# A change to a kernel

A Trainium2 kernel in raw Bass for eight cores. Each change is traced through the code before it is run; then its result is given, and at the end why.

## The inputs

From the reference program:

~~~python
D_MODEL = 1024
BATCH = 1
SEQ = 2048
DEPTH = 1
CONV_WIDTH = D_MODEL
CONV_K = 3
MLA_HEADS = 8
QK_NOPE = 128
QK_ROPE = 64
V_HEAD = 128
Q_LORA = 384
KV_LORA = 256
MLA_WIDTH = MLA_HEADS * V_HEAD
ROPE_THETA = 10000.0
Q_BLOCK = 128
EPS = 1e-6
_SEGMENTS = [CONV_WIDTH, CONV_WIDTH, CONV_WIDTH, CONV_WIDTH,
             Q_LORA, KV_LORA, QK_ROPE, MLA_WIDTH,
             D_MODEL, D_MODEL]
N_IN = int(sum(_SEGMENTS))
SPLIT_POINTS = [int(v) for v in np.cumsum(_SEGMENTS)[:-1]]
kernel_name = "hybrid_conv_mla_gated_merge"
_drawn_inputs = setup_inputs
def setup_inputs(seed: int = 0) -> dict:
    key = jax.random.key(seed)
    ks = jax.random.split(key, 20)
    f32 = jnp.float32
    def w(k, shape, fan_in):
        return jax.random.normal(k, shape, f32) * (fan_in ** -0.5)
    def gain(k, shape):
        return 1.0 + 0.01 * jax.random.normal(k, shape, f32)
    x = jax.random.normal(ks[0], (BATCH, SEQ, D_MODEL), f32)
    c = jax.random.normal(ks[1], (BATCH, D_MODEL), f32)
    positions = jnp.broadcast_to(jnp.arange(SEQ, dtype=jnp.int32)[None, :], (BATCH, SEQ))
    return {
        "x": x,
        "c": c,
        "positions": positions,
        "w_ada": w(ks[2], (DEPTH, D_MODEL, 3 * D_MODEL), D_MODEL) * 0.1,
        "b_ada": 0.01 * jax.random.normal(ks[3], (DEPTH, 3 * D_MODEL), f32),
        "g_pre": gain(ks[4], (DEPTH, D_MODEL)),
        "w_in": w(ks[5], (DEPTH, D_MODEL, N_IN), D_MODEL),
        "conv_w": w(ks[6], (DEPTH, CONV_K, CONV_WIDTH), CONV_K),
        "w_conv_out": w(ks[7], (DEPTH, CONV_WIDTH, D_MODEL), CONV_WIDTH),
        "g_q": gain(ks[8], (DEPTH, Q_LORA)),
        "w_uq": w(ks[9], (DEPTH, Q_LORA, MLA_HEADS * (QK_NOPE + QK_ROPE)), Q_LORA),
        "g_kv": gain(ks[10], (DEPTH, KV_LORA)),
        "w_ukv": w(ks[11], (DEPTH, KV_LORA, MLA_HEADS * (QK_NOPE + V_HEAD)), KV_LORA),
        "w_mla_out": w(ks[12], (DEPTH, MLA_WIDTH, D_MODEL), MLA_WIDTH),
        "w_out": w(ks[13], (DEPTH, D_MODEL, D_MODEL), D_MODEL),
        "g_post": gain(ks[14], (DEPTH, D_MODEL)),
    }
def setup_inputs(seed=0):
    import zlib
    import numpy as np
    out = dict(_drawn_inputs(seed))
    spreads = {}
    factors = {'b_ada': 5.474,
     'g_pre': 8.0,
     'g_q': 22.993,
     'w_uq': 6.15,
     'g_kv': 24.445,
     'w_ukv': 3.416,
     'w_mla_out': 3.444,
     'g_post': 64.0}
    for name, (base, spread) in spreads.items():
        noise = np.random.default_rng([zlib.crc32(name.encode()), seed]).standard_normal(out[name].shape)
        drawn = base * np.exp(spread * noise) if base else spread * noise
        out[name] = __import__('jax').numpy.asarray(drawn.astype(out[name].dtype))
    for name, factor in factors.items():
        out[name] = (out[name] * factor).astype(out[name].dtype)
    return out
~~~

## The kernel

This version passes the check below. Parts that the changes do not touch are left out, as marked.

~~~python
from contextlib import ExitStack
import numpy as np
import concourse.bass as bass
from concourse import mybir
CORES = 8
P = 128
SEQ, D = 2048, 1024
KD = D // P
SB = SEQ // P
RUN = P // CORES
OWN = SB * RUN
TB = OWN // P
CONV_K = 3
PAD = CONV_K - 1
HALO = SB * PAD
EXT = OWN + HALO
EXT_AT = [*range(0, EXT - P, P), EXT - P]
HEADS, NOPE, ROPE, VD = 8, 128, 64, 128
HALF = ROPE // 2
Q_LORA, KV_LORA = 384, 256
KQ, KL = Q_LORA // P, KV_LORA // P
KVW = KV_LORA + ROPE
EPS = 1e-6
ROPE_THETA = 10000.0
SCALE = float((NOPE + ROPE) ** -0.5)
MASKED = -3.0e38
CH = 512
# ... lines 28 to 31 left out
ACT = mybir.ActivationFunctionType
ALU = mybir.AluOpType
AX = mybir.AxisListType
C_BADA = 0
C_GPRE = C_BADA + 3 * KD
C_GQ = C_GPRE + KD
C_CONV = C_GQ + KQ
C_GPOST = C_CONV + CONV_K * KD
C_ROW = C_GPOST + KD
N_CST = C_ROW + 1
ROUND = 12582912.0
def _parts(x, bits, n):
    out = []
    for _ in range(n - 1):
        e = np.floor(np.log2(x))
        step = 2.0 ** (e - bits + 1)
        p = np.floor(x / step) * step
        out.append(float(p))
        x = x - p
    return out + [float(np.float32(x))]
TWO_PI = _parts(2.0 * np.pi, 8, 5)
TURN_STEPS = 2 + len(TWO_PI)
TAB_STEPS = 2 + 2 * (2 + len(TWO_PI)) + 1
TABLE = SB + TB
RAW = 4
RING, RING_F = 3, 5
AHEAD = 2
UNITS = []
TILES = []
FIRST = 5
START = FIRST + RING
ADA_RAW = 7
R_BANK, R_AT = FIRST - 1, 128
GKV_IN, HMASK_IN, INVF_IN = (D, KV_LORA), (D + KV_LORA, HALO), (D + KV_LORA + HALO, HALF)
ROWS = D + KV_LORA + HALO + HALF
START_LOADS = [({"x": "xt", "s": "scale", "t": "shift", "k": "kw", "o": "xo"}[w[0]], int(w[1:])) for w in
               ("s0 k0 x0 x1 s1 s2 x2 s3 x3 s4 k1 s5 x4 s6 x5 s7 x6 t0 t1 x7 t2 o0 o1 x8 t3 t4 x9 t5 t6 x10 t7 x11").split()]
def start_products():
    at = START_LOADS.index
    when = {(n, k): max(at(("xt", n)), at(("scale", k)) + 1, at(("kw", 2 * k // KD))) for n in range(FIRST) for k in range(KD)}
    return sorted(when, key=lambda p: (when[p], p[0], p[1]))
START_PRODUCTS = start_products()
START_FIRST, START_LAST = {}, {}
# ... lines 75 to 77 left out
EXTRA = {}
W_TILES = []
def _unit(kind, i, tile=None):
    if tile is not None and tile not in W_TILES:
        W_TILES.append(tile)
        TILES.append(tile)
    UNITS.append((kind, i, W_TILES.index(tile) if tile is not None else None))
def _behind(*work):
    EXTRA.setdefault(len(UNITS) - 1, []).append(work)
# ... lines 87 to 128 left out
    for pair in range(HEADS // 2):
# ... lines 130 to 138 left out
        if pair in (0, 2):
# ... lines 140 to 167 left out
M_A_BEHIND, GATE_B_BEHIND = ("w1", KQ + 7 * KD + 1), ("w1", KQ + 6 * KD + 5)
POS_BEHIND = ("xt", SB - 3)
TAB_UNITS = range(SB - 5, SB)
W_FINAL = len(W_TILES)
# ... lines 172 to 174 left out
UNIT_AT = {(kind, i): n for n, (kind, i, _) in enumerate(UNITS)}
TILE_AT = {t: s for s, t in enumerate(TILES)}
W_AT = {t: j for j, t in enumerate(W_TILES)}
LAST_USE = {}
for _n, (_, _, _j) in enumerate(UNITS):
    if _j is not None:
        LAST_USE[_j] = _n
N_UNITS = len(UNITS)
DEEP = 2 * RAW
DEEP_TO = TILE_AT[("w1", KQ + 5 * KD + 2)]
RAW_PLACE, RAW_TURN, RAW_BEFORE = {}, {}, {}
_held, _turn = {}, [0] * DEEP
for _s in range(FIRST, len(TILES)):
    _p = (_s - FIRST) % (DEEP if _s < DEEP_TO else RAW)
    RAW_PLACE[_s], RAW_TURN[_s], RAW_BEFORE[_s] = _p, _turn[_p], _held.get(_p)
    _held[_p] = _s
    _turn[_p] += 1
DEEP_LAST = max(W_AT[TILES[_s]] for _s in range(FIRST, DEEP_TO) if RAW_PLACE[_s] >= RAW and TILES[_s] in W_AT)
ROTARY = {}
for _kind, _i, _ in UNITS:
    if _kind == "qr":
        ROTARY[_i] = len(ROTARY)
def tile_width(t):
    kind = t[0]
    if kind in ("uq", "qr"):
        return 2 * Q_LORA
    return 1024
def latent_columns(i):
    n = ROPE if i == KL else P
    return slice(i * P, i * P + n), slice(i * D, i * D + KD * n), n
OL_PAIRS = [[], [0], [1], [2, 3]]
OL_EARLY = SB - 2
F_EARLY = 2
A_UNITS = [[0, 1, 2, 3], [4, 5], [6, 7]] + [[b] for b in range(8, SB)]
EXP_AHEAD = 2
CHUNKS, GROUPS = [], []
for _blocks in A_UNITS:
    _ch, _keys, _off = [], [], 0
# ... lines 213 to 220 left out
CHUNK_N, BANK_USE = {}, {}
_uses = [0] * 4
for _ch in CHUNKS:
    for _b, _c, _bank, _, _ in _ch:
        CHUNK_N[_b, _c] = len(CHUNK_N)
        BANK_USE[_b, _c] = (_bank, _uses[_bank])
        _uses[_bank] += 1
SCORE_USES = list(_uses)
SEGMENTS = {}
BLOCK_END = {}
for _u, _g in enumerate(GROUPS):
    for _i, _keys in enumerate(_g):
        for _b, _, _ in _keys:
# ... lines 234 to 236 left out
GROUP_N = {}
# ... lines 238 to 240 left out
GROUP_END = [max(s for (u, i, _), s in SEGMENTS.items() if GROUP_N[u, i] == n) for n in range(len(GROUP_N))]
def attention_steps():
    steps = [("scores", -1, i) for i in range(len(CHUNKS[0]))]
    late = []
# ... lines 245 to 247 left out
        late = []
# ... lines 249 to 262 left out
STEPS = attention_steps()
TURNS = {s[0:1] + s[1:]: n for n, s in enumerate(x for x in STEPS if x[0] in ("turn", "out"))}
P_LAST = {}
for _s, _n in TURNS.items():
    if _s[0] == "turn":
        P_LAST[_s[1]] = max(P_LAST.get(_s[1], 0), _n)
def build(nc, xo, xtok, pos, cst, crow, gkv, invf, hmask, wada, xall, xt, w1, kvw, uq, qr, uk, uv, mo, wo, out):
    with ExitStack() as ctx:
        sem = lambda name: ctx.enter_context(nc.semaphore(name))
        sems = lambda name, n: [sem(f"{name}{i}") for i in range(n)]
        psum = ctx.enter_context(nc.psum_tensor("psum", [P, 8, CH], F32))
        base = (nc.sbuf_base + 63) // 64 * 64
        def at(name, kib, shape, dt=F32):
            return nc.alloc_sbuf_tensor_at(name, [P] + list(shape), dt, offset=base + int(kib * 1024))
# ... lines 277 to 295 left out
        k_gain = at("k_gain", 2.59375, [KL])
# ... lines 297 to 300 left out
        top = at("top", 7.8125, [SB])
        neg_max = at("neg_max", 7.875, [SB])
        total = at("total", 7.9375, [SB])
        inverse = at("inverse", 8, [SB])
        R = 13.5625
        raw_a = at("raw", R, [RAW, 1024])
        R += 16
        w_hi = at("w_hi", R, [RING, 1024], F32R)
        w_lo = at("w_lo", R + 12, [RING, 1024], F32R)
        q_lat = at("q_lat", R + 24, [KQ, OWN])
        junk_l = at("junk_l", R + 27, [KV_LORA])
        rt_k = at("rt_k", R + 24, [4, 4, HALF])
        probs = at("probs", R, [2, SEQ])
# ... lines 314 to 323 left out
        zgate = at("zgate", R, [KD, OWN])
        ada_raw = [at(f"ada_raw{n}", R + kib, [D]) for n, kib in enumerate((-4, 0, 4, 56, 60, 64, 70 + 74))]
        R += 8
        raw_b = at("raw_b", R, [RAW, 1024])
        qd_hi = at("qd_hi", R, [HEADS, OWN], F32R)
        qd_lo = at("qd_lo", R + 8, [HEADS, OWN], F32R)
        o_lat = at("o_lat", R, [KL, HEADS, SB, RUN])
        R += 16
        x_raw = [at(f"x_raw{n}", R + 4 * n, [1024]) for n in range(4)]
        h_hi = at("h_hi", R, [KD, EXT], F32R)
        h_lo = at("h_lo", R + 9, [KD, EXT], F32R)
        kw_lo = at("kw_lo", R + 18, [KD, KVW], F32R)
        v_t = at("v_t", R + 18, [2, EXT])
# ... lines 337 to 379 left out
        kT_hi = at("kT_hi", R, [KL, SEQ], F32R)
        kT_lo = at("kT_lo", R + 16, [KL, SEQ], F32R)
        kn_hi = at("kn_hi", R + 32, [SB, KV_LORA], F32R)
        kn_lo = at("kn_lo", R + 48, [SB, KV_LORA], F32R)
        kr_hi = at("kr_hi", R + 64, [SEQ], F32R)
        kr_lo = at("kr_lo", R + 72, [SEQ], F32R)
        ol_hi = at("ol_hi", R, [KL, HEADS, OWN], F32R)
        ol_lo = at("ol_lo", R + 16, [KL, HEADS, OWN], F32R)
        o_g = at("o_g", R + 32, [HEADS, OWN])
        o_hi = at("o_hi", R + 40, [HEADS, OWN], F32R)
        o_lo = at("o_lo", R + 48, [HEADS, OWN], F32R)
        m_hi = at("m_hi", R + 56, [KD, OWN], F32R)
        m_lo = at("m_lo", R + 64, [KD, OWN], F32R)
        m_a2 = at("m_a2", R + 72, [KD, OWN])
        e_t = at("e_t", R + 32, [HEADS, OWN])
        sq_o = at("sq_o", R, [2, CH])
        m_a_d = nc.dram_tensor("m_a_d", (P, KD, OWN), F32)
        gate_b_d = nc.dram_tensor("gate_b_d", (P, KD, OWN), F32)
        cst_in = sem("cst_in")
        crow_in = sem("crow_in")
        row_in = sem("row_in")
        kw_scaled = sem("kw_scaled")
        lat_a = sem("lat_a")
        rope_a = sem("rope_a")
        xo_in = sems("xo_in", 2)
        x_in = sems("x_in", FIRST)
        pos_in = sem("pos_in")
        raw_in = sems("raw_in", DEEP)
        ada_in = sems("ada_in", ADA_RAW)
        ma_out = sem("ma_out")
        gb_out = sem("gb_out")
        ma_in = sem("ma_in")
        gb_in = sem("gb_in")
        xtok_in = sem("xtok_in")
# ... lines 414 to 464 left out
        s_full = sem("s_full")
# ... lines 466 to 469 left out
        t_free = sems("t_free", 2)
        pt_hi_r = sem("pt_hi_r")
        pv_done = sem("pv_done")
        iv_step = sem("iv_step")
        acc_free = sem("acc_free")
        ol_hi_r = sem("ol_hi_r")
        ol_lo_r = sem("ol_lo_r")
        f_full = sem("f_full")
        f_free = sems("f_free", 8)
        og_hi_r = sem("og_hi_r")
        og_lo_r = sem("og_lo_r")
        m_ready = sem("m_ready")
        m_hi_r = sem("m_hi_r")
# ... lines 483 to 490 left out
        def bank(n):
            return psum[:, n % 8, :]
        def wait_free(eng, n):
            eng.wait_ge(p_free[n % 8], n // 8 + 1)
        def free(ins, n):
            ins.then_inc(p_free[n % 8], 1)
        def unit(*key):
            return UNIT_AT[key]
        def w_split(j):
            if j < W_FINAL:
                slot = (j - FIRST) % RING
                return w_hi[:, slot, :], w_lo[:, slot, :]
            f = j - W_FINAL
            return f_hi[:, f % RING_F, :], f_lo[:, f % RING_F, :]
        def w_buffer_free(eng, j):
            f = j - W_FINAL - RING_F
            if j < START:
                return
            if j < W_FINAL:
                eng.wait_ge(p_full, LAST_USE[j - RING] + 1)
            elif f < 0:
                eng.wait_ge(s_full, len(CHUNK_N))
            elif f < 2:
                eng.wait_ge(f_full, (f + 1) * HEADS // 2)
            elif f < 2 + KD:
                eng.wait_ge(f_full, HEADS + f - 1)
            else:
                eng.wait_ge(wo_used, f - 2 - KD + 1)
        def raw_tile(s):
            place = RAW_PLACE[s]
            return raw_a[:, place, :] if place < RAW else raw_b[:, place - RAW, :]
        def tile_in(eng, t):
            if t[0] == "ada":
                eng.wait_ge(ada_in[t[1] % ADA_RAW], 16 * (t[1] // ADA_RAW + 1))
                return ada_raw[t[1] % ADA_RAW][:]
            s = TILE_AT[t]
            eng.wait_ge(raw_in[RAW_PLACE[s]], 16 * (RAW_TURN[s] + 1))
            return raw_tile(s)[:, 0:tile_width(t)]
        def stop_at(n):
            for m in range(n, -1, -1):
                if UNITS[m][2] is not None:
                    return TILE_AT[W_TILES[min(UNITS[m][2] + AHEAD, W_FINAL - 1)]]
        ACT_UNITS = {}
        for n, (kind, i, _) in enumerate(UNITS):
            if kind in ("v", "z", "zz", "kt", "q", "qrt", "qt"):
                ACT_UNITS[n] = len(ACT_UNITS) + 1
        def key_columns(k):
            half = 2 * D
            two = kw_raw[:, 0:half].rearrange("p (a k n) -> p a k n", a=KL, k=KD)[:, :, k, :]
            rope = kw_raw[:, half + k * ROPE:half + (k + 1) * ROPE]
            return (two, kw_s[:, k, 0:KV_LORA].rearrange("p (a n) -> p a n", a=KL)), (rope, kw_s[:, k, KV_LORA:])
        @blk.sync
        def _(sp):
            def load_ada(i):
                if i >= ADA_RAW:
                    sp.wait_ge(ada_done, i - ADA_RAW + 1)
                column = 2 * (i % KD) + (1 if i < KD else 0)
                sp.dma_start(ada_raw[i % ADA_RAW][:], wada[column]).then_inc(ada_in[i % ADA_RAW], 16)
            source = {"gate": wada, "stat": xall, "w1": w1, "xt": xt, "uq": uq, "qr": qr,
                      "uk": uk, "uv": uv, "mo": mo, "wo": wo}
            def load(s):
# ... lines 552 to 556 left out
                if RAW_BEFORE[s] is not None:
                    before = TILES[RAW_BEFORE[s]]
                    if before[0] == "gate":
                        sp.wait_ge(gate_done, before[1] + 1)
                    elif before[0] == "stat":
                        sp.wait_ge(stat_done, before[1] + 1)
                    else:
                        sp.wait_ge(wlo, W_AT[before] - FIRST + 1)
                n = {"gate": 2 * KD + i}.get(kind, i)
                sp.dma_start(raw_tile(s)[:, 0:tile_width(t)], source[kind][n]).then_inc(raw_in[place], 16)
            def load_rows():
                for row, (first, n) in ((gkv, GKV_IN), (hmask, HMASK_IN), (invf, INVF_IN)):
                    sp.dma_start(rows_in[0:1, first:first + n], row).then_inc(row_in, 16)
            def load_start(t):
                kind, i = t
                if kind in ("scale", "shift"):
                    load_ada(i + (KD if kind == "shift" else 0))
                elif kind == "kw":
                    for part in range(KL + 1):
                        _, part_i, width = latent_columns(part)
                        first = part_i.start + i * KD // 2 * width
                        cols = slice(first, first + KD // 2 * width)
                        sp.dma_start(kw_raw[:, cols], kvw[:, cols]).then_inc(kw_in[i], 16)
                elif kind == "xo":
                    rows = slice(i * KD // 2, (i + 1) * KD // 2)
# ... lines 582 to 591 left out
            for s, t in enumerate(TILES):
# ... lines 593 to 595 left out
                if t == POS_BEHIND:
                    sp.wait_ge(kw_lo_r, KD)
                    sp.wait_ge(p_full, FIRST)
                    sp.dma_start(pos_i[:], pos).then_inc(pos_in, 16)
                if t == M_A_BEHIND:
# ... lines 601 to 607 left out
                if t == ("mo", 1):
                    sp.wait_ge(s_full, len(CHUNK_N))
                    sp.wait_ge(ma_out, 16)
                    sp.dma_start(m_a2[:], m_a_d.ap()).then_inc(ma_in, 16)
                    sp.wait_ge(t_full, P_LAST[len(A_UNITS) - 2] + 1)
                    sp.wait_ge(gb_out, 16)
                    sp.dma_start(gate_b2[:], gate_b_d.ap()).then_inc(gb_in, 16)
                if t == ("wo", 1):
                    sp.wait_ge(t_full, P_LAST[len(A_UNITS) - 1] + 1)
                    sp.dma_start(x_own[:], xtok.rearrange("b p n -> p b n")).then_inc(xtok_in, 16)
            for tb in range(TB):
                for f in range(2):
                    sp.wait_ge(o_done, 2 * tb + f + 1)
                    sp.dma_start(out[tb, :, f * CH:(f + 1) * CH], o_fin[:, tb, f * CH:(f + 1) * CH]).then_inc(out_done, 16)
            sp.wait_ge(out_done, 16 * 2 * TB)
        def subtract(eng, out_, x, hi):
            return eng.tensor_tensor(out_, x, hi.bitcast(F32), ALU.subtract)
        def latents(heads, late):
            blocks = slice(OL_EARLY, SB) if late else slice(0, OL_EARLY)
            cols = slice(blocks.start * RUN, blocks.stop * RUN)
            return (o_lat[:, :, heads, blocks].rearrange("p a h b r -> p a h (b r)"),
                    ol_hi[:, :, heads, cols], ol_lo[:, :, heads, cols])
        def latents_low(eng, heads, part, signal):
            x, hi, lo = latents(heads, part == HEADS // 2)
            eng.wait_ge(ol_hi_r, part + 1)
            subtract(eng, lo, x, hi).then_inc(signal, 1)
        def two_heads(pair):
            return slice(2 * pair, 2 * pair + 2)
        def turned_rows(tb, half):
            return qr_s[:, 8 * tb:8 * tb + 8, 4 * half:4 * half + 4, :].rearrange("p b h r -> p b (h r)")
        def pair_rows(qt, a, pair):
            return qt[:, a, :, two_heads(pair), :].rearrange("p b h r -> p b (h r)")
        @blk.gpsimd
        def _(pool):
# ... lines 642 to 648 left out
            pool.iota(iota_f[:], pattern=[[1, P]], base=0, channel_multiplier=0,
                      allow_small_or_imprecise_dtypes=True).then_inc(ready, 1)
            def key_level():
                pool.wait_ge(st_step, 5)
                wait_free(pool, unit("kvb", KL))
                pool.tensor_tensor(lat_r[:], lat_r[:], r_tok[:].unsqueeze(2).to_broadcast([P, SB, ROPE]), ALU.mult)\
                    .then_inc(rope_a, 1)
                pool.wait_ge(rope_a, 1)
                pool.tensor_tensor(lat_r[:], lat_r[:], kv_bias[:, KV_LORA:].unsqueeze(1).to_broadcast([P, SB, ROPE]), ALU.add)\
                    .then_inc(rope_a, 1)
                pool.wait_ge(rope_a, 2)
# ... lines 660 to 680 left out
            def h_low(k):
                pool.wait_ge(hhi_ready, k + 1)
                subtract(pool, h_lo[:, k, :], h_f[:, k, :], h_hi[:, k, :]).then_inc(hlo_ready, 1)
# ... lines 684 to 689 left out
        def _(act):
# ... lines 691 to 695 left out
            def prepare(t):
                kind, i = t
                if kind == "stat":
                    x = tile_in(act, t)
                    act.activation(x, x, ACT.Square, accum_out=x_ss[:, i:i + 1]).then_inc(stat_done, 1)
                elif t in W_AT:
                    j = W_AT[t]
                    x = tile_in(act, t)
                    w_buffer_free(act, j)
                    act.activation(w_split(j)[0][:, 0:tile_width(t)], x, ACT.Copy).then_inc(whi, 1)
            def key_weight(k):
                act.wait_ge(kw_in[2 * k // KD], 48)
                act.wait_ge(col_step, k + 2)
                for raw, scaled in key_columns(k):
                    ins = act.activation(scaled, raw, ACT.Copy, scale=a_col[:, k:k + 1])
                ins.then_inc(kw_scaled, 1)
                act.wait_ge(kw_scaled, k + 1)
                act.activation(kw_hi[:, k, :], kw_s[:, k, :], ACT.Copy).then_inc(kw_hi_r, 1)
            def latent_out(b):
                act.wait_ge(p_full, b + 1)
                act.activation(lat[:, b, :], bank(b)[:, 0:KV_LORA], ACT.Copy)
                free(act.activation(lat_r[:, b, :], bank(b)[:, KV_LORA:KVW], ACT.Copy), b)
            def own_rows(first):
                act.wait_ge(xr_ready, 1 + first // (KD // 2))
                act.wait_ge(col_step, KD + 2)
                for k in range(first, first + 2):
                    act.activation(h_f[:, k, :], h_f[:, k, :], ACT.Identity, bias=ada[:, k:k + 1],
                                   scale=a_col[:, k:k + 1]).then_inc(hf_ready, 1)
                    act.wait_ge(hf_ready, k + 1)
                    act.activation(h_hi[:, k, :], h_f[:, k, :], ACT.Copy).then_inc(hhi_ready, 1)
# ... lines 726 to 741 left out
            def y_high(i):
                act.wait_ge(y_ready, i + 1)
                act.activation(y_hi[:, i, :], y_t[:, i % 2, :], ACT.Copy).then_inc(yhi_r, 1)
# ... lines 745 to 763 left out
            for n, (kind, i, _) in enumerate(UNITS):
# ... lines 765 to 826 left out
                elif kind == "kt":
# ... lines 828 to 830 left out
                    act.wait_ge(p_full, n + 1)
                    act.activation(dst, bank(n), ACT.Copy).then_inc(u_act, 1)
                elif kind == "q":
                    act.wait_ge(p_full, n + 1)
                    if i == 0:
                        act.wait_ge(wlo, DEEP_LAST - FIRST + 1)
                    act.activation(qd_hi[:, two_heads(i), :], bank(n).rearrange("p (h t) -> p h t", h=2), ACT.Copy).then_inc(u_act, 1)
                elif kind == "qrt":
                    tb, half = i
                    act.wait_ge(p_full, n + 1)
                    act.activation(turned_rows(tb, half), bank(n).rearrange("p (b n) -> p b n", b=8), ACT.Copy).then_inc(u_act, 1)
                elif kind == "qt":
                    pair, a = i
# ... lines 844 to 846 left out
                    act.activation(pair_rows(qt_hi, a, pair), bank(n).rearrange("p (b n) -> p b n", b=SB),
                                   ACT.Copy, scale=k_gain[:, a:a + 1]).then_inc(u_act, 1)
                for work in EXTRA.get(n, []):
                    key_extra(*work)
            def exponentials(u, first, end):
                for b, c, s_bank, off, w in CHUNKS[u][first:end]:
                    if c == 0:
                        act.wait_ge(nm_ready, b + 1)
                    if off == 0 and u >= 2:
                        act.wait_ge(t_full, P_LAST[u - 2] + 1)
                    act.activation(probs[:, u % 2, off:off + w], psum[:, s_bank, 0:w], ACT.Exp,
                                   bias=neg_max[:, b:b + 1], scale=SCALE,
                                   accum_out=row_sum[:, b, c:c + 1]).then_inc(s_free[s_bank], 1)
            exponentials(0, 0, len(CHUNKS[0]))
            for what, u, i in STEPS:
                if what == "turn":
                    k, g = TURNS[what, u, i], GROUP_N[u, i]
                    w = P * len(GROUPS[u][i])
                    act.wait_ge(t_full, k + 1)
                    if g >= 3:
                        act.wait_ge(pv_done, GROUP_END[g - 3] + 1)
                    act.activation(pt_hi[:, g % 3, 0:w], psum[:, 4 + k % 2, 0:w], ACT.Copy).then_inc(pt_hi_r, 1)
                    if len(A_UNITS[u]) == 1:
                        exponentials(u, i + EXP_AHEAD, i + EXP_AHEAD + 1)
                    if u == len(A_UNITS) - 1:
                        act.wait_ge(s_full, len(CHUNK_N))
                        early = TURNS["out", u - 1, OL_EARLY - 1]
                        act.wait_ge(t_free[early % 2], early // 2 + 1)
                        for pair in OL_PAIRS[i]:
                            x, hi, _ = latents(two_heads(pair), False)
                            act.activation(hi, x, ACT.Copy).then_inc(ol_hi_r, 1)
                        if i == HEADS // 2 - 1:
                            for f in range(F_EARLY):
                                prepare(W_TILES[W_FINAL + f])
                elif what == "out":
                    k = TURNS[what, u, i]
                    act.wait_ge(t_full, k + 1)
                    for a in range(KL):
                        ins = act.activation(o_lat[:, a, :, i, :],
                                             psum[:, 4 + k % 2, a * P:(a + 1) * P].rearrange("p (h r) -> p h r", r=RUN),
                                             ACT.Copy, scale=k_gain[:, a:a + 1])
                    ins.then_inc(t_free[k % 2], 1)
                elif what == "softmax" and u + 1 < len(A_UNITS):
                    exponentials(u + 1, 0, EXP_AHEAD if len(A_UNITS[u + 1]) == 1 else len(CHUNKS[u + 1]))
            act.wait_ge(pv_done, len(SEGMENTS))
            act.wait_ge(t_free[(len(TURNS) - 1) % 2], (len(TURNS) + 1) // 2)
            x, hi, _ = latents(slice(0, HEADS), True)
            act.activation(hi, x, ACT.Copy).then_inc(ol_hi_r, 1)
            for f in range(F_EARLY, 4):
                prepare(W_TILES[W_FINAL + f])
            for h in range(HEADS):
                act.wait_ge(f_free[h % 4], h // 4 + 1)
                act.activation(o_hi[:, h, :], o_g[:, h, :], ACT.Copy).then_inc(og_hi_r, 1)
            prepare(W_TILES[W_FINAL + 4])
            for n in range(KD):
                prepare(W_TILES[W_FINAL + RING_F + n])
                act.wait_ge(m_ready, n + 1)
                act.activation(m_hi[:, n, :], m_a2[:, n, :], ACT.Copy).then_inc(m_hi_r, 1)
            for j in range(W_FINAL + RING_F + KD, len(W_TILES)):
                prepare(W_TILES[j])
            act.activation(o_t[:, 0, 3:4], ones[:, 0:1], ACT.Sqrt)
            for tb in range(TB):
                for f in range(2):
                    q = 2 * tb + f
                    act.wait_ge(o_full, q + 1)
                    if q >= 2:
                        act.wait_ge(o_sq_r, q - 1)
                    act.activation(sq_o[:, f, :], psum[:, q, :], ACT.Square, accum_out=o_ss[:, tb, f:f + 1]).then_inc(o_sq_r, 1)
                act.wait_ge(o_step, 6 * tb + 2)
                act.activation(o_t[:, tb, 1:2], o_t[:, tb, 0:1], ACT.Sqrt).then_inc(o_root, 1)
        @blk.vector
        def _(dve):
            def newton(r, root, mean, step, done):
                dve.reciprocal(r, root).then_inc(step, 1)
                dve.wait_ge(step, done + 1)
                dve.scalar_tensor_tensor(out=root, in0=r, scalar=-0.5, in1=r, op0=ALU.mult, op1=ALU.mult).then_inc(step, 1)
                dve.wait_ge(step, done + 2)
                dve.tensor_tensor(root, root, mean, ALU.mult).then_inc(step, 1)
                dve.wait_ge(step, done + 3)
                dve.scalar_tensor_tensor(out=r, in0=root, scalar=1.5, in1=r, op0=ALU.add, op1=ALU.mult).then_inc(step, 1)
                dve.wait_ge(step, done + 4)
# ... lines 928 to 930 left out
            def modulation(t, column):
                x = tile_in(dve, t)
                dve.scalar_tensor_tensor(out=x, in0=x, scalar=1.0, in1=c_row[:], op0=ALU.mult, op1=ALU.mult,
                                         accum_out=ada[:, column:column + 1])\
                   .then_inc(ada_done if t[0] == "ada" else gate_done, 1)
            def prepare(t):
                kind, i = t
                if kind == "gate":
                    modulation(t, 2 * KD + i)
                elif t in W_AT:
                    j = W_AT[t]
                    cols = slice(0, tile_width(t))
                    hi, lo = w_split(j)
                    dve.wait_ge(whi, j - FIRST + 1)
                    subtract(dve, lo[:, cols], raw_tile(TILE_AT[t])[:, cols], hi[:, cols]).then_inc(wlo, 1)
            dve.tensor_scalar(scale_b[:], consts[:, C_BADA + KD:C_BADA + 2 * KD], 1.0, None, ALU.add).then_inc(col_step, 1)
            dve.wait_ge(col_step, 1)
            def tree(half):
                rows = squares[:, half * KD // 2:(half + 1) * KD // 2, :]
                dve.wait_ge(sq_ready, half + 1)
                dve.tensor_tensor(rows[:, 0:2, :], rows[:, 0:2, :], rows[:, 2:4, :], ALU.add).then_inc(sqs_ready, 1)
                dve.wait_ge(sqs_ready, 2 * half + 1)
                dve.tensor_tensor(rows[:, 0, :], rows[:, 0, :], rows[:, 1, :], ALU.add).then_inc(sqs_ready, 1)
                if half:
                    dve.wait_ge(sqs_ready, 4)
                    dve.tensor_tensor(squares[:, 0, :], squares[:, 0, :], squares[:, KD // 2, :], ALU.add).then_inc(sqs_ready, 1)
            def own_root():
                dve.wait_ge(ss_ready, 1)
                dve.tensor_scalar(r_o[:, 0, :], psum[:, R_BANK, 0:len(EXT_AT)], 1.0 / D, EPS, ALU.mult, ALU.add).then_inc(ro_step, 1)
                dve.wait_ge(ro_root, 1)
                newton(r_o[:, 2, :], r_o[:, 1, :], r_o[:, 0, :], ro_step, 1)
                for b in range(len(EXT_AT)):
                    ins = dve.tensor_scalar(r_diag[:, b, :], ident[:], r_o[:, 2, b:b + 1], None, ALU.mult)
                ins.then_inc(ro_step, 1)
            def normed(half):
                rows = slice(half * KD // 2, (half + 1) * KD // 2)
                dve.wait_ge(rb_ready, 1)
                dve.tensor_tensor(h_f[:, rows, :], h_f[:, rows, :],
                                  psum[:, R_BANK, R_AT:R_AT + EXT].unsqueeze(1).to_broadcast([P, KD // 2, EXT]),
                                  ALU.mult).then_inc(xr_ready, 1)
            def shift(first, end):
                for k in range(first, end):
                    modulation(("ada", KD + k), k)
                if end == KD:
                    dve.wait_ge(ada_done, 2 * KD)
                    dve.tensor_tensor(ada[:, 0:KD], ada[:, 0:KD], consts[:, C_BADA:C_BADA + KD], ALU.add).then_inc(col_step, 1)
                    dve.wait_ge(col_step, KD + 2)
            def key_low(k):
                dve.wait_ge(kw_hi_r, k + 1)
                subtract(dve, kw_lo[:, k, :], kw_s[:, k, :], kw_hi[:, k, :]).then_inc(kw_lo_r, 1)
# ... lines 981 to 997 left out
            def y_low(i):
                dve.wait_ge(yhi_r, i + 1)
                subtract(dve, y_lo[:, i, :], y_t[:, i % 2, :], y_hi[:, i, :]).then_inc(ylo_r, 1)
# ... lines 1001 to 1203 left out
            def row_maximum(u, i):
                b, c, s_bank, _, w = CHUNKS[u][i]
                dve.wait_ge(s_full, CHUNK_N[b, c] + 1)
                dve.tensor_reduce(row_max[:, b, c:c + 1], psum[:, s_bank, 0:w], AX.X, ALU.max).then_inc(mx_step, 1)
                maxima[0] += 1
                if c < b // 4:
# ... lines 1210 to 1212 left out
                if c > 0:
                    most = top[:, b:b + 1]
                    dve.tensor_reduce(most, row_max[:, b, 0:c + 1], AX.X, ALU.max).then_inc(mx_step, 1)
                    maxima[0] += 1
                    dve.wait_ge(mx_step, maxima[0])
                dve.tensor_scalar(neg_max[:, b:b + 1], most, -SCALE, None, ALU.mult).then_inc(nm_ready, 1)
            def normalise(b):
                for c in range(b // 4 + 1):
                    s_bank, use = BANK_USE[b, c]
                    dve.wait_ge(s_free[s_bank], use + 1)
                dve.tensor_reduce(total[:, b:b + 1], row_sum[:, b, 0:b // 4 + 1], AX.X, ALU.add).then_inc(iv_step, 1)
                dve.wait_ge(iv_step, 2 * b + 1)
                dve.reciprocal(inverse[:, b:b + 1], total[:, b:b + 1]).then_inc(iv_step, 1)
                dve.wait_ge(iv_step, 2 * b + 2)
                dve.wait_ge(pv_done, BLOCK_END[b] + 1)
                if b >= 4:
                    dve.wait_ge(t_full, [k for s, k in TURNS.items() if s[0] == "out" and s[2] == b - 4][0] + 1)
                dve.tensor_scalar(o_n[:, b % 4, :], psum[:, 6 + b % 2, 0:KV_LORA], inverse[:, b:b + 1], None,
                                  ALU.mult).then_inc(acc_free, 1)
            for what, u, i in STEPS:
                if what == "scores":
                    row_maximum(u + 1, i)
                elif what == "turn":
                    k, g = TURNS[what, u, i], GROUP_N[u, i]
                    w = P * len(GROUPS[u][i])
                    dve.wait_ge(pt_hi_r, g + 1)
                    subtract(dve, pt_lo[:, g % 3, 0:w], psum[:, 4 + k % 2, 0:w], pt_hi[:, g % 3, 0:w]).then_inc(t_free[k % 2], 1)
                    if u == len(A_UNITS) - 1:
                        for pair in OL_PAIRS[i]:
                            latents_low(dve, two_heads(pair), pair, ol_lo_r)
                elif what == "sum":
                    for b, j, _ in GROUPS[u][i]:
                        if j == b:
                            normalise(b)
            def gated_low(h):
                dve.wait_ge(og_hi_r, h + 1)
                subtract(dve, o_lo[:, h, :], o_g[:, h, :], o_hi[:, h, :]).then_inc(og_lo_r, 1)
            def gated(h):
                dve.wait_ge(f_full, h + 1)
                dve.tensor_tensor(o_g[:, h, :], psum[:, h % 4, 0:OWN], zgate[:, h, :], ALU.mult).then_inc(f_free[h % 4], 1)
            for f in range(F_EARLY):
                prepare(W_TILES[W_FINAL + f])
            latents_low(dve, slice(0, HEADS // 2), HEADS // 2, ol_lo_r)
            latents_low(dve, slice(HEADS // 2, HEADS), HEADS // 2, ol_lo_r)
            for h in range(HEADS):
                gated(h)
                if h in (1, 3):
                    prepare(W_TILES[W_FINAL + F_EARLY + h // 2])
                if h >= 1:
                    gated_low(h - 1)
            gated_low(HEADS - 1)
            prepare(W_TILES[W_FINAL + 4])
            def merged_low(n):
                dve.wait_ge(m_hi_r, n + 1)
                subtract(dve, m_lo[:, n, :], m_a2[:, n, :], m_hi[:, n, :]).then_inc(m_lo_r, 1)
            for n in range(KD):
                prepare(W_TILES[W_FINAL + RING_F + n])
# ... lines 1270 to 1272 left out
                dve.wait_ge(ma_in, 16)
                dve.tensor_tensor(e_t[:, n, :], psum[:, 4 + n % 4, 0:OWN], gate_b2[:, n, :], ALU.mult).then_inc(f_free[4 + n % 4], 1)
                dve.wait_ge(f_free[4 + n % 4], n // 4 + 1)
                dve.tensor_tensor(m_a2[:, n, :], m_a2[:, n, :], e_t[:, n, :], ALU.add).then_inc(m_ready, 1)
# ... lines 1277 to 1282 left out
            for tb in range(TB):
                st = lambda n: o_t[:, tb, n:n + 1]
                def gained(f):
                    half = slice(f * CH, (f + 1) * CH)
                    dve.wait_ge(o_sq_r, 2 * tb + f + 1)
                    dve.tensor_tensor(o_fin[:, tb, half], psum[:, 2 * tb + f, :], gg[:, half], ALU.mult).then_inc(o_gained, 1)
                dve.wait_ge(o_sq_r, 2 * tb + 1)
                dve.tensor_scalar(st(0), o_ss[:, tb, 0:1], 1.0 / D, EPS, ALU.mult, ALU.add).then_inc(o_step, 1)
# ... lines 1291 to 1304 left out
        def _(pe):
            def passes(out_, a, b, start, stop):
                pe.matmul(out_, a[0], b[1], start=start, stop=False)
                pe.matmul(out_, a[1], b[0], start=False, stop=False)
                return pe.matmul(out_, a[0], b[0], start=False, stop=stop)
# ... lines 1310 to 1321 left out
            def own_sums():
                pe.wait_ge(sqs_ready, 5)
                wait_free(pe, R_BANK)
                for b, first in enumerate(EXT_AT):
                    ins = pe.matmul(psum[:, R_BANK, b:b + 1], squares[:, 0, first:first + P], ones[:, 0:1], start=True, stop=True,
                                    skip_group_check=True)
                ins.then_inc(ss_ready, 1)
            def own_roots():
                pe.wait_ge(ro_step, 6)
                for b, first in enumerate(EXT_AT):
                    new = EXT_AT[b - 1] + P - first if b else 0
                    ins = pe.matmul(psum[:, R_BANK, R_AT + first + new:R_AT + first + P], ones[:], r_diag[:, b, new:], start=True,
                                    stop=True, skip_group_check=True)
                ins.then_inc(rb_ready, 1)
            def split_ready(j):
                pe.wait_ge(wlo, j - FIRST + 1)
            def columns(pair, k, n=P):
                return tuple(x[:, k * n:(k + 1) * n] for x in pair)
# ... lines 1340 to 1434 left out
            for what, u, i in STEPS:
                if what == "scores":
# ... lines 1437 to 1448 left out
                    if last:
                        if b == 0:
                            pe.wait_ge(ready, 7)
                        ins = pe.matmul(o[:, w - P:w], ident_b[:], mask_b[:], start=False, stop=True)
                    ins.then_inc(s_full, 1)
                elif what == "turn":
                    k = TURNS[what, u, i]
                    if k >= 2:
                        pe.wait_ge(t_free[k % 2], k // 2)
                    for m, (b, key, off) in enumerate(GROUPS[u][i]):
                        s_bank, use = BANK_USE[b, key // 4]
# ... lines 1460 to 1463 left out
                elif what == "sum":
                    k, g = TURNS["turn", u, i], GROUP_N[u, i]
                    pe.wait_ge(t_free[k % 2], k // 2 + 1)
                    keys = GROUPS[u][i]
                    for m, (b, key, _) in enumerate(keys):
# ... lines 1469 to 1473 left out
                        if m + 1 == len(keys) or keys[m + 1][0] != b:
                            ins.then_inc(pv_done, 1)
                elif what == "out":
                    k = TURNS[what, u, i]
                    pe.wait_ge(t_free[k % 2], k // 2)
                    pe.wait_ge(acc_free, i + 1)
                    for a in range(KL):
# ... lines 1481 to 1484 left out
            for s in range(2):
                pe.wait_ge(t_free[s], (len(TURNS) + 1 - s) // 2)
            pe.wait_ge(acc_free, SB)
            for h in range(HEADS):
                j = W_FINAL + h // 4
                split_ready(j)
                if h in (0, HEADS // 2):
                    pe.wait_ge(ol_lo_r, HEADS // 2 + 1 + h // (HEADS // 2))
                if h >= 4:
                    pe.wait_ge(f_free[h % 4], h // 4)
                for a in range(KL):
                    ins = passes(psum[:, h % 4, 0:OWN], columns(w_split(j), KL * (h % 4) + a),
                                 (ol_hi[:, a, h, :], ol_lo[:, a, h, :]), a == 0, a == KL - 1)
                ins.then_inc(f_full, 1)
# ... lines 1499 to 1526 left out
def kernel(x, c, positions, w_ada, b_ada, g_pre, w_in, conv_w, w_conv_out, g_q, w_uq, g_kv, w_ukv,
# ... lines 1528 to 1532 left out
    def cols(v, n):
        return _np.ascontiguousarray(v.reshape(n, P).T)
    def tiles(w):
        k, n = w.shape
        return w.reshape(k // P, P, n // P, P).transpose(2, 1, 0, 3).reshape(n // P, P, k)
# ... lines 1538 to 1572 left out
    for core in range(CORES):
        own = (_np.arange(SB)[:, None] * P + core * RUN + _np.arange(RUN)).reshape(-1)
        halo = (_np.arange(SB)[:, None] * P + core * RUN - PAD + _np.arange(PAD)).reshape(-1)
        at = _np.concatenate([own, _np.maximum(halo, 0)])
# ... lines 1577 to 1589 left out
    for name, a in maps[0].items():
        args[name] = nc.dram_tensor(f"in_{name}", a.shape, _mybir.dt.from_np(a.dtype), kind="ExternalInput").ap()
    out = nc.dram_tensor("out", (TB, P, D), F32, kind="ExternalOutput").ap()
# ... lines 1593 to 1597 left out
~~~

## The check

Each version is built for the chip and then run in the instruction-level simulator with its race detector on. The run must end, and the outputs must be finite and agree with the reference within bounds. A version can fail by a data race, a semaphore race, a deadlock, NaN or inf, wrong values, a read of memory that it has not written, or a refusal by the build. The simulator fills memory that was never written with NaN and refuses most reads of bytes that still belong to an earlier tile.

## Change 1, to the kernel above

~~~diff
--- before.py
+++ after.py
@@ -183,13 +183,15 @@
 DEEP = 2 * RAW
 DEEP_TO = TILE_AT[("w1", KQ + 5 * KD + 2)]
 RAW_PLACE, RAW_TURN, RAW_BEFORE = {}, {}, {}
-_held, _turn = {}, [0] * DEEP
+RAW_F = 8
+FINAL = TILE_AT[W_TILES[W_FINAL]]
+_held, _turn = {}, [0] * (DEEP + RAW_F)
 for _s in range(FIRST, len(TILES)):
-    _p = (_s - FIRST) % (DEEP if _s < DEEP_TO else RAW)
+    _p = DEEP + (_s - FINAL) % RAW_F if _s >= FINAL else (_s - FIRST) % (DEEP if _s < DEEP_TO else RAW)
     RAW_PLACE[_s], RAW_TURN[_s], RAW_BEFORE[_s] = _p, _turn[_p], _held.get(_p)
     _held[_p] = _s
     _turn[_p] += 1
-DEEP_LAST = max(W_AT[TILES[_s]] for _s in range(FIRST, DEEP_TO) if RAW_PLACE[_s] >= RAW and TILES[_s] in W_AT)
+DEEP_LAST = max(W_AT[TILES[_s]] for _s in range(FIRST, DEEP_TO) if RAW <= RAW_PLACE[_s] and TILES[_s] in W_AT)
 ROTARY = {}
 for _kind, _i, _ in UNITS:
     if _kind == "qr":
@@ -202,8 +204,6 @@
 def latent_columns(i):
     n = ROPE if i == KL else P
     return slice(i * P, i * P + n), slice(i * D, i * D + KD * n), n
-OL_PAIRS = [[], [0], [1], [2, 3]]
-OL_EARLY = SB - 2
 F_EARLY = 2
 A_UNITS = [[0, 1, 2, 3], [4, 5], [6, 7]] + [[b] for b in range(8, SB)]
 EXP_AHEAD = 2
@@ -304,6 +304,7 @@
         inverse = at("inverse", 8, [SB])
         R = 13.5625
         raw_a = at("raw", R, [RAW, 1024])
+        ol_lo = at("ol_lo", R, [KL, HEADS, OWN], F32R)
         R += 16
         w_hi = at("w_hi", R, [RING, 1024], F32R)
         w_lo = at("w_lo", R + 12, [RING, 1024], F32R)
@@ -327,7 +328,7 @@
         raw_b = at("raw_b", R, [RAW, 1024])
         qd_hi = at("qd_hi", R, [HEADS, OWN], F32R)
         qd_lo = at("qd_lo", R + 8, [HEADS, OWN], F32R)
-        o_lat = at("o_lat", R, [KL, HEADS, SB, RUN])
+        ol_hi = at("ol_hi", R, [KL, HEADS, OWN], F32R)
         R += 16
         x_raw = [at(f"x_raw{n}", R + 4 * n, [1024]) for n in range(4)]
         h_hi = at("h_hi", R, [KD, EXT], F32R)
@@ -383,8 +384,7 @@
         kn_lo = at("kn_lo", R + 48, [SB, KV_LORA], F32R)
         kr_hi = at("kr_hi", R + 64, [SEQ], F32R)
         kr_lo = at("kr_lo", R + 72, [SEQ], F32R)
-        ol_hi = at("ol_hi", R, [KL, HEADS, OWN], F32R)
-        ol_lo = at("ol_lo", R + 16, [KL, HEADS, OWN], F32R)
+        raw_f = at("raw_f", R, [RAW_F, 1024])
         o_g = at("o_g", R + 32, [HEADS, OWN])
         o_hi = at("o_hi", R + 40, [HEADS, OWN], F32R)
         o_lo = at("o_lo", R + 48, [HEADS, OWN], F32R)
@@ -392,7 +392,7 @@
         m_lo = at("m_lo", R + 64, [KD, OWN], F32R)
         m_a2 = at("m_a2", R + 72, [KD, OWN])
         e_t = at("e_t", R + 32, [HEADS, OWN])
-        sq_o = at("sq_o", R, [2, CH])
+        sq_o = at("sq_o", R + 32, [2, CH])
         m_a_d = nc.dram_tensor("m_a_d", (P, KD, OWN), F32)
         gate_b_d = nc.dram_tensor("gate_b_d", (P, KD, OWN), F32)
         cst_in = sem("cst_in")
@@ -404,7 +404,7 @@
         xo_in = sems("xo_in", 2)
         x_in = sems("x_in", FIRST)
         pos_in = sem("pos_in")
-        raw_in = sems("raw_in", DEEP)
+        raw_in = sems("raw_in", DEEP + RAW_F)
         ada_in = sems("ada_in", ADA_RAW)
         ma_out = sem("ma_out")
         gb_out = sem("gb_out")
@@ -473,7 +473,6 @@
         iv_step = sem("iv_step")
         acc_free = sem("acc_free")
         ol_hi_r = sem("ol_hi_r")
-        ol_lo_r = sem("ol_lo_r")
         f_full = sem("f_full")
         f_free = sems("f_free", 8)
         og_hi_r = sem("og_hi_r")
@@ -518,6 +517,8 @@
                 eng.wait_ge(wo_used, f - 2 - KD + 1)
         def raw_tile(s):
             place = RAW_PLACE[s]
+            if place >= DEEP:
+                return raw_f[:, place - DEEP, :]
             return raw_a[:, place, :] if place < RAW else raw_b[:, place - RAW, :]
         def tile_in(eng, t):
             if t[0] == "ada":
@@ -562,6 +563,8 @@
                         sp.wait_ge(stat_done, before[1] + 1)
                     else:
                         sp.wait_ge(wlo, W_AT[before] - FIRST + 1)
+                elif place >= DEEP:
+                    sp.wait_ge(s_full, len(CHUNK_N))
                 n = {"gate": 2 * KD + i}.get(kind, i)
                 sp.dma_start(raw_tile(s)[:, 0:tile_width(t)], source[kind][n]).then_inc(raw_in[place], 16)
             def load_rows():
@@ -622,15 +625,10 @@
             sp.wait_ge(out_done, 16 * 2 * TB)
         def subtract(eng, out_, x, hi):
             return eng.tensor_tensor(out_, x, hi.bitcast(F32), ALU.subtract)
-        def latents(heads, late):
-            blocks = slice(OL_EARLY, SB) if late else slice(0, OL_EARLY)
-            cols = slice(blocks.start * RUN, blocks.stop * RUN)
-            return (o_lat[:, :, heads, blocks].rearrange("p a h b r -> p a h (b r)"),
-                    ol_hi[:, :, heads, cols], ol_lo[:, :, heads, cols])
-        def latents_low(eng, heads, part, signal):
-            x, hi, lo = latents(heads, part == HEADS // 2)
-            eng.wait_ge(ol_hi_r, part + 1)
-            subtract(eng, lo, x, hi).then_inc(signal, 1)
+        def out_columns(x, a, b):
+            return x[:, a, :, b * RUN:(b + 1) * RUN]
+        def turned_out(k, a):
+            return psum[:, 4 + k % 2, a * P:(a + 1) * P].rearrange("p (h r) -> p h r", r=RUN)
         def two_heads(pair):
             return slice(2 * pair, 2 * pair + 2)
         def turned_rows(tb, half):
@@ -868,30 +866,16 @@
                     act.activation(pt_hi[:, g % 3, 0:w], psum[:, 4 + k % 2, 0:w], ACT.Copy).then_inc(pt_hi_r, 1)
                     if len(A_UNITS[u]) == 1:
                         exponentials(u, i + EXP_AHEAD, i + EXP_AHEAD + 1)
-                    if u == len(A_UNITS) - 1:
-                        act.wait_ge(s_full, len(CHUNK_N))
-                        early = TURNS["out", u - 1, OL_EARLY - 1]
-                        act.wait_ge(t_free[early % 2], early // 2 + 1)
-                        for pair in OL_PAIRS[i]:
-                            x, hi, _ = latents(two_heads(pair), False)
-                            act.activation(hi, x, ACT.Copy).then_inc(ol_hi_r, 1)
-                        if i == HEADS // 2 - 1:
-                            for f in range(F_EARLY):
-                                prepare(W_TILES[W_FINAL + f])
+                    if u == len(A_UNITS) - 1 and 1 <= i <= F_EARLY:
+                        prepare(W_TILES[W_FINAL + i - 1])
                 elif what == "out":
                     k = TURNS[what, u, i]
                     act.wait_ge(t_full, k + 1)
                     for a in range(KL):
-                        ins = act.activation(o_lat[:, a, :, i, :],
-                                             psum[:, 4 + k % 2, a * P:(a + 1) * P].rearrange("p (h r) -> p h r", r=RUN),
-                                             ACT.Copy, scale=k_gain[:, a:a + 1])
-                    ins.then_inc(t_free[k % 2], 1)
+                        act.activation(out_columns(ol_hi, a, i), turned_out(k, a), ACT.Copy,
+                                       scale=k_gain[:, a:a + 1]).then_inc(ol_hi_r, 1)
                 elif what == "softmax" and u + 1 < len(A_UNITS):
                     exponentials(u + 1, 0, EXP_AHEAD if len(A_UNITS[u + 1]) == 1 else len(CHUNKS[u + 1]))
-            act.wait_ge(pv_done, len(SEGMENTS))
-            act.wait_ge(t_free[(len(TURNS) - 1) % 2], (len(TURNS) + 1) // 2)
-            x, hi, _ = latents(slice(0, HEADS), True)
-            act.activation(hi, x, ACT.Copy).then_inc(ol_hi_r, 1)
             for f in range(F_EARLY, 4):
                 prepare(W_TILES[W_FINAL + f])
             for h in range(HEADS):
@@ -1237,23 +1221,25 @@
                     w = P * len(GROUPS[u][i])
                     dve.wait_ge(pt_hi_r, g + 1)
                     subtract(dve, pt_lo[:, g % 3, 0:w], psum[:, 4 + k % 2, 0:w], pt_hi[:, g % 3, 0:w]).then_inc(t_free[k % 2], 1)
-                    if u == len(A_UNITS) - 1:
-                        for pair in OL_PAIRS[i]:
-                            latents_low(dve, two_heads(pair), pair, ol_lo_r)
+                    if u == len(A_UNITS) - 1 and i >= len(GROUPS[u]) - F_EARLY:
+                        prepare(W_TILES[W_FINAL + i - len(GROUPS[u]) + F_EARLY])
                 elif what == "sum":
                     for b, j, _ in GROUPS[u][i]:
                         if j == b:
                             normalise(b)
+                elif what == "out":
+                    k = TURNS[what, u, i]
+                    dve.wait_ge(ol_hi_r, KL * i + KL)
+                    for a in range(KL):
+                        ins = dve.scalar_tensor_tensor(out=out_columns(ol_lo, a, i), in0=turned_out(k, a), scalar=k_gain[:, a:a + 1],
+                                                       in1=out_columns(ol_hi, a, i).bitcast(F32), op0=ALU.mult, op1=ALU.subtract)
+                    ins.then_inc(t_free[k % 2], 1)
             def gated_low(h):
                 dve.wait_ge(og_hi_r, h + 1)
                 subtract(dve, o_lo[:, h, :], o_g[:, h, :], o_hi[:, h, :]).then_inc(og_lo_r, 1)
             def gated(h):
                 dve.wait_ge(f_full, h + 1)
                 dve.tensor_tensor(o_g[:, h, :], psum[:, h % 4, 0:OWN], zgate[:, h, :], ALU.mult).then_inc(f_free[h % 4], 1)
-            for f in range(F_EARLY):
-                prepare(W_TILES[W_FINAL + f])
-            latents_low(dve, slice(0, HEADS // 2), HEADS // 2, ol_lo_r)
-            latents_low(dve, slice(HEADS // 2, HEADS), HEADS // 2, ol_lo_r)
             for h in range(HEADS):
                 gated(h)
                 if h in (1, 3):
@@ -1488,8 +1474,6 @@
             for h in range(HEADS):
                 j = W_FINAL + h // 4
                 split_ready(j)
-                if h in (0, HEADS // 2):
-                    pe.wait_ge(ol_lo_r, HEADS // 2 + 1 + h // (HEADS // 2))
                 if h >= 4:
                     pe.wait_ge(f_free[h % 4], h // 4)
                 for a in range(KL):
~~~

### Trace

1. The diff, in order.
 - Ring tables: tiles from `FINAL` on get places 8..15 (`RAW_F = 8`).
 - `OL_PAIRS` and `OL_EARLY` are removed.
 - `ol_lo` moves onto `raw_a`, and `ol_hi` takes the address of `o_lat`.
 - `raw_f` sits at the address of `kT_hi`; `sq_o` moves to R + 32.
 - `raw_in` grows to 16 semaphores, and `ol_lo_r` is removed.
 - `raw_tile` and `load` learn the new places.
 - `latents` is replaced by `out_columns` and `turned_out`.
 - ACT: an "out" step writes `ol_hi` directly; `prepare` moves to turns 1 and 2 of the last unit; two closing waits go.
 - DVE: an "out" step writes `ol_lo` and increments `t_free`; `prepare` moves into the last turns.
 - PE: the `ol_lo_r` wait goes.

2. Ring arithmetic. Final tiles are 2 for the value projection, 8 `mo`, 8 `wo`, since `w_buffer_free` splits at `f < 2` and `f < 2 + KD`. Tile f takes place 8 + f % 8. f = 0 gives place 8, turn 0, before None. f = 7 gives place 15. f = 8 gives place 8, turn 1, before f = 0, with the wait `wlo >= W_AT[before] - FIRST + 1`. f = 17 gives place 9, turn 2, threshold 48. `tile_in` reads the same tables. Pre-final tiles keep their places, and `DEEP_LAST` looks only below `DEEP_TO`. The numbers agree.

3. Can a DMA into `raw_f` hit live keys? `raw_f` is 8 × 4 KiB = 32 KiB, exactly `kT_hi` and `kT_lo` (16 KiB each). The first eight loads take `sp.wait_ge(s_full, len(CHUNK_N))`, the completion of every score chunk. `kn_hi` starts at R + 32, beyond it. Later loads wait for `wlo`; DVE made that increment after `whi`, so both readers are done. Closed by the `elif`.

4. Does anything else use R..R+32 late? The old `ol_hi` and `ol_lo` have left, `sq_o` has left, and `o_g`, `e_t`, `o_hi`, `m_hi` and `m_a2` begin at R + 32 or above. Declarations in lines 337 to 379 are not printed, so an alias there is undecided.

5. `sq_o` at R + 32 is 4 KiB over `o_g` and `e_t`. ACT writes it after `o_full`, a product over all eight merged rows. `merged_low(n)` waits for `m_hi_r`, which ACT raises after `m_ready`, which follows the add that reads `e_t[n]`. `o_g` was read earlier by ACT itself and by `gated_low`, whose output the `mo` products consume. The last reads precede the first square.

6. `ol_lo` on `raw_a`: 2·8·256·4 = 16 KiB against 4·1024·4 = 16 KiB. Who still reads `raw_a`? The final tiles no longer go there. The last pre-final tile is read by ACT before `whi` and by DVE in its own subtract, both before the attention steps. In the passing code final tiles were loaded there as soon as their predecessors were split, so no other tensor lived there during attention. DVE's own last read there comes before its `wlo` increment, PE waits for that in `split_ready` before the scores, and DVE waits for `s_full` before it writes `ol_lo`, so this write after its own reads is ordered.

7. `ol_hi` on the old `o_lat` bytes: same size, same engine, same steps, so the earlier owners (`qd_hi`, `qd_lo`, `raw_b`) are finished by what finished them for `o_lat`. `ol_hi` is now the final operand, with column b·16 + r of head h; the old copy used `(b r)` flattened. The same layout.

8. Operands of an "out" step. `turned_out` is [128, 8, 16], and `out_columns(ol_hi, a, b)` is [128, 8, 16]. `scalar_tensor_tensor` has in0 in PSUM, in1 in SBUF and a [P, 1] scalar in SBUF: one PSUM tensor, which the Trainium skill's PSUM page permits. The result is psum·gain − hi, the remainder of what ACT rounded. All start at partition 0, and writes to SBUF as F32R match the other subtracts. DVE now reads `k_gain`: ACT has already read it for "qt" and signals `ol_hi_r` afterwards, so that write is ordered before DVE.

9. Can ACT and DVE meet in bank 4 + k % 2? ACT makes two increments of `ol_hi_r` per block. DVE waits for `KL*i + KL`: block 0 gives 2, block 7 gives 16, block 15 gives 32. Outs ascend, as the count `KL*i + KL` requires. DVE starts after both ACT reads. PE reuses the bank on `t_free[k % 2] >= k // 2`, now raised by DVE after its second read. Each turn k still yields one increment of `t_free[k % 2]`, all from DVE in order, so PE's thresholds hold.

10. Deadlock: DVE at "out" waits for ACT's "out", which waits for PE's "out", which waits for `acc_free` and an earlier `t_free`, raised at earlier steps. `attention_steps` is partly unprinted, but every engine walks the same `STEPS`. ACT's look-ahead exponentials wait for `nm_ready`, from a "scores" step; the passing code already had those waits, and the new DVE wait points only to the same step. No cycle appears.

11. Early prepares. The last unit is block 15, 16 keys; the old `OL_PAIRS[i]` indexing of four entries implies 4 groups. ACT prepares f = 0 at turn 1 and f = 1 at turn 2. DVE subtracts f = 0 at turn 2 and f = 1 at turn 3. Each DVE wait on `whi` is fed by an earlier ACT step. SP needs all `s_full`, which ACT itself demanded at turn 0 of this unit before, so PE can reach it. Tiles 2, 3 and 4 follow in matching order on both engines.

12. Do `f_lo` slots 0, 1 or `f_hi` slots 2, 3, now possibly written before the last `pv_done`, touch live attention data? `w_buffer_free` asks only `s_full` for the first five, and ACT already wrote slots 0 and 1 mid-attention. The addresses are unprinted, so this stays an open risk without evidence for a fault.

13. The removed PE wait. PE waits for `t_free[s] >= (len(TURNS) + 1 - s) // 2` on both slots before the head products. The last "out" increment follows both `ol_lo` writes and, through `ol_hi_r`, all `ol_hi` writes. ACT's last "out" also follows every exponential, so banks 0 to 3 are free. Closed.

14. ACT's removed closing waits. `o_hi` over `kn` is written after `f_free`, hence after `f_full`, hence after all value products. `o_g` likewise.

15. SP now runs further ahead: `("wo", 1)`, f = 11, waits for the split of f = 3 instead of f = 7. The `x_own` load keeps its own wait `P_LAST[...] + 1`, and the `gate_b2` and `m_a2` loads keep theirs. The addresses of `x_own` and `gate_b2` are unprinted.

16. Semaphores grow by 7 net; the total cannot be formed. Peak SBUF does not grow, since all moved tensors overlay existing ones.

17. Weighing: no fault follows from the printed lines. The riskiest new access is DVE's second read of the turned bank with the `ol_lo` write, closed by `dve.wait_ge(ol_hi_r, KL * i + KL)` and by `t_free` moving to DVE. What remains is unseen aliases of `raw_f`, `f_lo` and `x_own`, which would show as a race. The forecast is a pass.

Verdict before the run: it passes the check (chance of passing: 80 in 100).

### Result

The version passed the check. It also gave the right result on a Trainium2 chip.

## Why change 1 passed

A near version failed with a data race:

~~~text
PsumBankConflict: PSUM bank conflict (core 0): DVE READ(psum) and the earlier Activation READ(psum) both use PSUM bank 5, partitions 0-31, and nothing orders them: the earlier instruction is Activation instruction #329 and engine DVE is only synchronized with Activation instructions through #328.
Prior Instruction I-1335 : ACT Activation out=[dt.float32r@ol_hi_105_set+2048:[[4096, 128], [256, 8], [1, 16]]] in=[dt.float32@psum_set+2688:[[4096, 128], [1, 128]], 0, dt.float32@k_gain_68_set+1:[[2, 128], [1, 1]], 0] func=ActivationFunctionType.Copy  update:S[ol_hi_r]++1
[cut]
~~~

From that version to this one:

~~~diff
--- before.py
+++ after.py
@@ -1230,6 +1230,6 @@
                 elif what == "out":
                     k = TURNS[what, u, i]
+                    dve.wait_ge(ol_hi_r, KL * i + KL)
                     for a in range(KL):
-                        dve.wait_ge(ol_hi_r, KL * i + a + 1)
                         ins = dve.scalar_tensor_tensor(out=out_columns(ol_lo, a, i), in0=turned_out(k, a), scalar=k_gain[:, a:a + 1],
                                                        in1=out_columns(ol_hi, a, i).bitcast(F32), op0=ALU.mult, op1=ALU.subtract)
~~~

The easiest place to break is the "out" step, where ACT and DVE now both read `turned_out(k, a)`. Both values of `a` lie in one bank, 4 + k % 2, as two 128-column halves. The deciding rule is in the skill's PSUM page and in the message: two engines must not access one bank × quadrant at once, reads against reads and disjoint columns included.

`dve.wait_ge(ol_hi_r, KL * i + KL)` stands before the DVE loop. ACT adds one increment per `a`, so block 0 needs 2 and block 15 needs 32, and DVE starts after both ACT reads. The second DVE read then raises `t_free[k % 2]`, which PE needs before it rewrites the bank. ACT meets that bank again only after PE's next result.

The near version waited inside the loop for `KL * i + a + 1`. In the message, ACT #329 reads psum+2688 = 5·512 + 128 and writes `ol_hi`+2048 = 8·256, which is a = 1, block 0, bank 5. DVE was synchronized only through #328, likely the a = 0 copy. `ol_hi_r >= 1` proves the data of a = 0, but ACT may still be reading the other half of bank 5. The message does not print the DVE instruction; the first read, a = 0, is the likely one.

The trace in hindsight. The forecast was right. Step 9 decided it: "DVE starts after both ACT reads", with 2, 16 and 32 for blocks 0, 7 and 15, then the `t_free` hand-over to PE. One premise is wrong and harmless: step 12 lets ACT write `f_hi` slots 2 and 3 before the last `pv_done`. Those writes come after ACT's last "out", whose `t_full` wait follows PE's `acc_free >= 16`, and `normalise(15)` raises that count only after its own wait for the last `pv_done`. Only the early writes, such as `f_lo` slots 0 and 1, can precede it. The recount agrees on places 8 to 15, threshold 48 for f = 17, 16 KiB for `ol_lo`, and 7 more semaphores net.

Steps 4, 12 and 15 left unprinted aliases of `raw_f`, `f_lo`, `x_own` and `gate_b2` open, and step 10 leaned on partly unprinted `attention_steps`. The simulator run met no race or deadlock there, which settles those doubts for the check; the right chip result is a separate finding.

To carry over. When a second engine begins to read a PSUM bank × quadrant in pieces, check that its first read waits for the other engine's last access to that bank × quadrant, or that the accesses still to come wait for that read, because a wait for the matching piece orders the data but leaves the bank × quadrant shared.
